# A change to a kernel

A Trainium2 kernel in raw Bass. Each change is traced through the code before it is run; then its result is given, and at the end why.

## The inputs

From the reference program:

~~~python
D_MODEL = 2048
BATCH = 1
SEQ = 256
DEPTH = 1
HEAD_DIM = 128
MIX_WIDTH = D_MODEL
A_HEADS = MIX_WIDTH // (2 * HEAD_DIM)
B_HEADS = MIX_WIDTH // (2 * HEAD_DIM)
A_WIDTH = A_HEADS * HEAD_DIM
B_WIDTH = B_HEADS * HEAD_DIM
DIFF_DIM = HEAD_DIM // 2
IN_WIDTH = 3 * A_WIDTH + 3 * B_WIDTH
DILATED_CONFIGS = ((128, 1), (512, 4), (2048, 16))
ROPE_THETA = 500000.0
ROPE_FRACTION = 4
D_FF = ((-(-8 * D_MODEL // 3) + 255) // 256) * 256
Q_BLOCK = 128
RMS_EPS = 1e-6
SUBLN_EPS = 1e-5
NEG_INF = -1e30
FOX_HEADS = 8
FOX_HD = 128
FOX_WIDTH = FOX_HEADS * FOX_HD
MLSTM_HEADS = 4
MLSTM_DQK = 128
MLSTM_DV = 256
MLSTM_QK_WIDTH = MLSTM_HEADS * MLSTM_DQK
MLSTM_V_WIDTH = MLSTM_HEADS * MLSTM_DV
MLSTM_CHUNK = 64
D_FF_2 = 5632
CONV_W = 3
EPS = 1e-6
OFF_FQ = 0
OFF_FK = OFF_FQ + FOX_WIDTH
OFF_FV = OFF_FK + FOX_WIDTH
OFF_FF = OFF_FV + FOX_WIDTH
OFF_MQ = OFF_FF + FOX_HEADS
OFF_MK = OFF_MQ + MLSTM_QK_WIDTH
OFF_MV = OFF_MK + MLSTM_QK_WIDTH
OFF_MO = OFF_MV + MLSTM_V_WIDTH
def setup_inputs(seed=0):
    out = dict(first_inputs(seed))
    for name, value in second_inputs(seed + 1).items():
        if name != "x":
            out[name + "_2"] = value
    return out
def setup_inputs(seed=0):
    import zlib
    import numpy as np
    out = dict(_drawn_inputs(seed))
    spreads = {}
    factors = {'lambda_qk': 8.0,
     'subln': 3.917,
     'norm_ffn': 3.302,
     'q_norm_g_2': 4.08,
     'k_norm_g_2': 3.201,
     'm_i_bias_2': 64.0,
     'conv_b_2': 4.135}
    for name, (base, spread) in spreads.items():
        noise = np.random.default_rng([zlib.crc32(name.encode()), seed]).standard_normal(out[name].shape)
        drawn = base * np.exp(spread * noise) if base else spread * noise
        out[name] = __import__('jax').numpy.asarray(drawn.astype(out[name].dtype))
    for name, factor in factors.items():
        out[name] = (out[name] * factor).astype(out[name].dtype)
    return out
~~~

## The kernel

This version passes the check below. Parts that the changes do not touch are left out, as marked.

~~~python
from contextlib import ExitStack
import math
import concourse.bass as bass
from concourse import mybir
F32 = mybir.dt.float32
F32R = mybir.dt.float32r
ALU = mybir.AluOpType
ACT = mybir.ActivationFunctionType
X = mybir.AxisListType.X
P = 128
D = 2048
S = 256
NT = S // P
KT = D // P
HEADS = 8
M_HEADS = 4
M_DV = 256
HALF = HEADS * P
FF = 5632
# ... lines 20 to 24 left out
UK = 2
W = 512
NS = 4
WH = 384
C3 = 3 * HALF
THIRDS = (2048, 2048, FF - 4096)
OFF_GATES_F = C3
OFF_M = OFF_GATES_F + HEADS
# ... lines 33 to 35 left out
NG = HEADS + 2 * M_HEADS
# ... lines 37 to 39 left out
CONV_T = 2 * FF // P
def plan():
    phases, unit, by_act, by_dve = {}, 0, 0, 0
# ... lines 43 to 45 left out
        unit, by_act, by_dve = unit + units, by_act + act, by_dve + dve
    def ffn(name):
        for t, width in enumerate(THIRDS):
            n = width // W
            add(f"{name}_up{t}", 16 * n, 0, 4 * n)
            add(f"{name}_down{t}", 4 * (width // (UK * P)), 0, 8)
# ... lines 52 to 65 left out
PH = plan()
# ... lines 67 to 74 left out
START_BANKS = (4, 5, 6, 7, 2, 3, 4, 5)
FREE = 3
def at(i, c, step):
    return c if i is None else i * step + c
class Head:
    def __init__(self, i, first, per):
        self.i, self.first, self.per = i, first, per
# ... lines 82 to 110 left out
        self.y_lo = one("y_lo")
def two_blocks(nc, a, out):
    ctx = ExitStack()
    with ctx:
        def sb(name, shape, dt=F32):
            return ctx.enter_context(nc.sbuf_tensor(name, [P, *shape], dt))
        def sem(name):
            return ctx.enter_context(nc.semaphore(name))
        x = sb("x", [NT, D])
        xT_hi, xT_lo = sb("xT_hi", [KT * S], F32R), sb("xT_lo", [KT * S], F32R)
        yT_hi, yT_lo = sb("yT_hi", [KT * S], F32R), sb("yT_lo", [KT * S], F32R)
        raw = [sb(f"raw{j}", [UK, W]) for j in range(NS)]
        w_hi = [sb(f"w_hi{j}", [UK, W], F32R) for j in range(NS)]
# ... lines 124 to 129 stand in the diff
        rope_b = sb("rope_b", [2, NT * 4, 16])
        gain = sb("gain", [N_GAIN])
# ... lines 132 to 161 left out
        ps = [ctx.enter_context(nc.psum_tensor(f"ps{j}", [P, W], F32)) for j in range(8)]
# ... lines 163 to 171 left out
        tanh_z = tiles4(z2f[:, 4 * S:8 * S], S)
        tok_gate = z1f[:, 8 * (S + PAD):8 * (S + PAD) + NT * W].rearrange("p (t n) -> p t n", t=NT)
# ... lines 174 to 179 stand in the diff
        ga_buf = [[z2[:, 0, 0:W], z2[:, 1, 0:W]], [z2[:, 0, HALF:HALF + W], z2[:, 0, 2 * HALF:2 * HALF + W]],
                  [z1f[:, NT * (D + W):][:, t * W:(t + 1) * W] for t in range(NT)], [gm_buf[:, t, :] for t in range(NT)]]
# ... lines 182 to 186 left out
        raw_landed = [sem(f"raw_landed{j}") for j in range(NS)]
        hi_ready, lo_ready = sem("hi_ready"), sem("lo_ready")
        slot_used = sem("slot_used")
        by_act, by_dve = sem("evac_by_act"), sem("evac_by_dve")
        x_landed = [sem(f"x_landed{j}") for j in range(4)]
        rows_landed, ident_landed = sem("rows_landed"), sem("ident_landed")
# ... lines 193 to 195 left out
        kt_T, kt_hi, kt_lo = sem("kt_T"), sem("kt_hi"), sem("kt_lo")
        x_sq, part_sq, ss_ready = sem("x_sq"), sem("part_sq"), sem("ss_ready")
        ms_ready, rstd_ready, norm1_step = sem("ms_ready"), sem("rstd_ready"), sem("norm1_step")
        x_kept, fresh_ready = sem("x_kept"), sem("fresh_ready")
        lam_step, lam_exp, lam_ready = sem("lam_step"), sem("lam_exp"), sem("lam_ready")
        r_diag, r_bc_T, r_bc_ready = sem("r_diag"), sem("r_bc_T"), sem("r_bc_ready")
        ffn_scale, tok_tanh_ready, tok_T, tok_hi, tok_lo = (sem(n) for n in (
            "ffn_scale", "tok_tanh_ready", "tok_T", "tok_hi", "tok_lo"))
        tanh_ready, silu_step, act_hi, act_lo = sem("tanh_ready"), sem("silu_step"), sem("act_hi"), sem("act_lo")
        conv_start, conv_step, pad_set = sem("conv_start"), sem("conv_step"), sem("pad_set")
        gate_hi, gate_lo = sem("gate_hi"), sem("gate_lo")
        gates_done, gates_evac, gates_step, gates_act, log_f = (sem(n) for n in (
            "gates_done", "gates_evac", "gates_step", "gates_act", "log_f"))
        cum_done, cum_read, decay_ready = sem("cum_done"), sem("cum_read"), sem("decay_ready")
# ... lines 210 to 215 stand in the diff
        hm = HeadSems(sem, "mlstm", ("rope",))
        hf = HeadSems(sem, "fox", ("rope", "row_max", "coef", "mixed"))
        block = ctx.enter_context(nc.Block())
        ds = bass.ds
        def rows(w, k0=0, k1=None):
            r = w[k0:w.shape[0] if k1 is None else k1].rearrange("(u k p) n -> u p k n", k=UK, p=P)
            return [r[j] for j in range(r.shape[0])]
        def nothing(u):
# ... lines 224 to 226 left out
        def evac_free(sem_, name, col, i, g):
            return sem_, at(i, FREE + PH[name][col] + 2 * g - 2, 4)
        BY_ACT, BY_DVE = 1, 2
        SUMMED = {base: PH[name][BY_DVE] for base, name in ((KT, "out_a"), (2 * KT, "ffn1_down2"), (4 * KT, "out2"))}
        CAUSAL_COLS = ((0, 0, P), (1, P, S))
        @block.sync
        def _(sp):
# ... lines 234 to 240 left out
            def load(n, i, step, src, width):
                sp.wait_ge(lo_ready, at(i, n + 1, step))
                sp.dma_start(raw[n % NS][:, :, 0:width], src).then_inc(raw_landed[n % NS], 16)
            def heads_turn(name, i, c0, behind=None):
                cols = a["w_in"][0][:, c0:c0 + C3].rearrange("(u k p) (c n) -> u k p c n", k=UK, p=P, c=3)
                n = PH[name][0]
                for g in range(2):
                    for u in range(8):
                        src = [cols[u][k][:, :, ds(at(i, g * P, 2 * P), P)] for k in range(UK)]
                        sp.wait_ge(lo_ready, at(i, n + 1, 16))
                        for k in range(UK):
                            sp.dma_start(raw[n % NS][:, k, 0:WH].rearrange("p (c n) -> p c n", c=3), src[k])\
                              .then_inc(raw_landed[n % NS], 16)
# ... lines 254 to 271 stand in the diff
            late = G_SUBLN - G_FFN
            small += [(gain_rows[late:late + 1, 1, :], a["subln"]), (gain_rows[late + 1:late + 2, 1, :], a["q_norm_g_2"]),
# ... lines 274 to 295 left out
            for i in range(2):
                for j in range(8):
                    n = PH["out_b"][0] + j
                    src, c = rows(w_out, HALF, D)[j % 4], (2 * i + j // 4) * W
                    if n < N_SPLIT and i == 0:
                        sp.wait_ge(lo_ready, n + 1)
                        for k in range(UK):
# ... lines 303 to 330 stand in the diff
                sp.wait_ge(by_dve, FREE + PH["ffn2_down2"][BY_DVE] + 2 * g + 2)
                sp.dma_start(out_v[:, :, cols], x[:, :, cols]).then_inc(stored, 16)
            sp.wait_ge(stored, 16 * 4)
        @block.tensor
        def _(pe):
            def by_token(acc, src, kt, n, k, width, first, last):
                hi, lo = src
                for t in range(NT):
# ... lines 339 to 342 left out
                    mm = pe.matmul(o, lo[:, q], w_hi[n % NS][:, k, 0:width], start=False, stop=last)
                return mm
            def by_feature(acc, src, kt, n, k, first, last):
                hi, lo = (v[:, kt * S:(kt + 1) * S] for v in src)
                for f in range(4):
# ... lines 348 to 351 left out
                    mm = pe.matmul(o, w_lo[n % NS][:, k, c], hi, start=False, stop=last and f % 2 == 1)
                return mm
            def group(name, i, step, g, units, src, kt0, free, width=W, feature=False, ready=None, behind=nothing, u0=None, also=None):
# ... lines 355 to 358 left out
                for u in range(units):
# ... lines 360 to 363 left out
                    for k in range(UK):
                        j = u * UK + k
                        if feature:
                            mm = by_feature(pair[g], src, kt0 + j, n, k, j == 0, j == units * UK - 1)
                        else:
                            mm = by_token(pair[g], src, kt0 + j, n, k, width, j == 0, j == units * UK - 1)
                    mm.then_inc(slot_used, 1)
                    behind(u0 + u)
            def tiles_ready(base):
                return lambda u: pe.wait_ge(kt_lo, base + UK * (u + 1))
# ... lines 374 to 465 left out
            def small_T():
# ... lines 467 to 470 left out
                for j in range(4):
                    mm = pe.transpose(ps[5][:, j * CONV_T:(j + 1) * CONV_T], conv_rows[:, j, :], ident[0:CONV_T, 0:CONV_T])
                mm.then_inc(rows_T, 1)
            xT, yT = (xT_hi, xT_lo), (yT_hi, yT_lo)
            def behind(u):
                if u < 6:
                    start_more(2 + u)
                if u == 8:
                    small_T()
                if u == 10:
                    pe.wait_ge(gain_ready, 3)
                diff_head(u - 10, Head(0, 0, 0))
            heads_turn("in_b", 0, behind, tiles_ready(0))
            with pe.Fori(1, 4) as i:
                def behind(u):
                    diff_head(u + 6, Head(i, -2, 2))
                    diff_head(u - 2, Head(i, -1, 2))
                    diff_head(u - 10, Head(i, 0, 2))
                heads_turn("in_b", i, behind)
            def behind(u):
                diff_head(u + 6, Head(0, 6, 0))
                diff_head(u - 2, Head(0, 7, 0))
                dil_head(u - 10, Head(0, 0, 0))
            heads_turn("in_a", 0, behind)
            with pe.Fori(1, 4) as i:
                def behind(u):
                    dil_head(u + 6, Head(i, -2, 2))
                    dil_head(u - 2, Head(i, -1, 2))
                    dil_head(u - 10, Head(i, 0, 2))
                heads_turn("in_a", i, behind)
            def behind(u):
                dil_head(u + 6, Head(0, 6, 0))
                dil_head(u, Head(0, 7, 0), LAST_DIL_STEPS)
            pe.wait_ge(by_act, FREE + PH["out_b"][BY_ACT] - 2)
            pe.wait_ge(hb.y_lo, FREE + HEADS)
            for i in range(2):
# ... lines 507 to 545 stand in the diff
                for t, width in enumerate(THIRDS):
                    up, down, n_fg, units = f"ffn1_up{t}", f"ffn1_down{t}", width // W, width // (UK * P)
                    def up_turn(i, behind):
# ... lines 549 to 566 stand in the diff
                        residual(down, units, yT, 0, 2 * KT, ready=act_ready, first=first)
                    else:
                        for i in range(2):
                            for g in range(2):
                                group(down, i, 2 * units, g, units, yT, 0, evac_free(by_dve, down, BY_DVE, i, g), ready=act_ready,
                                      behind=first if i == 0 else nothing)
                    fg0 += n_fg
# ... lines 574 to 580 stand in the diff
                    group("in_m", i, 16, g, 8, xT, 0, evac_free(by_act, "in_m", BY_ACT, i, g), ready=tiles_ready(2 * KT),
                          also=(by_dve, FREE + PH["in_m"][BY_DVE]) if g else None, behind=behind if i == 0 else nothing)
            def gates():
                pe.wait_ge(gate_lo, 1)
                o = ps[4][0:NG, 0:S]
                for kt in range(KT):
# ... lines 587 to 589 left out
                    mm = pe.matmul(o, gate_w_lo[:, kt, :], xT_hi[:, c], start=False, stop=kt == KT - 1)
                mm.then_inc(gates_done, 1)
            def gates_back():
                pe.wait_ge(gates_copied, 1)
                for t in range(NT):
                    mm = pe.transpose(ps[5][:, t * NG:(t + 1) * NG], gates_T[:, t * P:(t + 1) * P], ident[0:NG, 0:NG])
# ... lines 596 to 601 left out
            def behind(u):
                if u == 0:
                    gates()
                if u == 3:
                    gates_back()
                if u == 8:
                    cumulate()
# ... lines 609 to 636 left out
            def fox_head(u, h, at_units):
# ... lines 638 to 640 left out
                if u == u_scores:
                    pe.wait_ge(hf.qkT, h.upto(2))
                    pe.wait_ge(diag_ready, h.upto(2, 2 * M_HEADS + 2))
                    for t, c, n in CAUSAL_COLS:
                        pe.matmul(ps[6][:, c:c + n], qkT[:, 0, t * P:(t + 1) * P], qkT[:, 1, 0:n], start=True, stop=False)
                        for kt in range(t + 1):
                            mm = pe.matmul(ps[6][:, c + kt * P:c + (kt + 1) * P], ones[:], diag[:, kt, :],
# ... lines 648 to 657 left out
            with pe.Fori(0, 4) as i:
                def behind(u):
                    fox_head(u, Head(i, 0, 1), FOX_M_STEPS)
                group("gate_m", i, 12, 0, 8, xT, 0, (by_act, at(i, FREE + PH["gate_m"][BY_ACT] - 2, 2)), behind=behind,
                      also=(hf.y_lo, Head(i, 0, 1).num(1, FREE)))
                group("gate_m", i, 12, 1, 4, yT, HEADS, (by_dve, at(i, FREE + PH["gate_m"][BY_DVE], 2)), behind=behind, u0=8)
            pe.wait_ge(by_act, FREE + PH["gate_a"][BY_ACT])
            with pe.Fori(0, 2) as i:
                def behind(u):
                    for g in range(2):
                        fox_head(u - 8 * g, Head(i, M_HEADS + g, 2), FOX_A_STEPS)
                for g in range(2):
# ... lines 670 to 679 stand in the diff
                    mm = pe.matmul(ps[4][:, t * P:(t + 1) * P], ones[:], diag[:, t, :], start=True, stop=True)
                mm.then_inc(r_bc_T, 1)
            def ffn2():
                fg0 = 0
                for t, width in enumerate(THIRDS):
                    up, down, n_fg, units = f"ffn2_up{t}", f"ffn2_down{t}", width // W, width // (UK * P)
                    def up_turn(i, behind=nothing):
                        for g in range(2):
# ... lines 688 to 694 stand in the diff
                    if t == 0:
                        up_turn(0, behind)
                    with pe.Fori(1 if t == 0 else 0, n_fg) as i:
                        up_turn(i)
                    def act_ready(u, f=fg0):
# ... lines 700 to 706 left out
        def _(act):
# ... lines 708 to 713 left out
            def turn(name, i, units, behind=nothing, width=W, ahead=True):
                for u in range(units):
                    if ahead or u + NS < units:
                        split(PH[name][0] + NS + u, i, units, width if u + NS < units else W)
                    behind(u)
# ... lines 719 to 804 left out
            turn("in_b", 0, 16, behind, WH)
            with act.Fori(1, 4) as i:
                def behind(u):
                    diff_head(u + 6, Head(i, -2, 2))
                    diff_head(u - 2, Head(i, -1, 2))
                    diff_head(u - 10, Head(i, 0, 2))
# ... lines 811 to 816 stand in the diff
                dil_head(u - 10, Head(0, 0, 0))
                heads_out(u, "in_a", 0, z2)
            turn("in_a", 0, 16, behind, WH)
            with act.Fori(1, 4) as i:
                def behind(u):
                    dil_head(u + 6, Head(i, -2, 2))
                    dil_head(u - 2, Head(i, -1, 2))
                    dil_head(u - 10, Head(i, 0, 2))
                    heads_out(u, "in_a", i, z2)
                turn("in_a", i, 16, behind, WH)
            def behind(u):
                dil_head(u + 6, Head(0, 6, 0))
                dil_head(u, Head(0, 7, 0), LAST_DIL_STEPS)
            turn("out_b", 0, 8, behind)
            turn("out_b", 1, 8)
            def row_squares(name, q, e):
                act.wait_ge(by_dve, FREE + PH[name][BY_DVE] + 2 * q + 2)
                for t in range(NT):
                    act.wait_ge(part_sq, FREE + 8 * e + 2 * q + t)
                    nc.scalar.activation(junk[:], fresh[q % 2][:, t, :], ACT.Square, accum_out=part_ss[:, t, q:q + 1]).then_inc(part_sq, 1)
            def x_hi(q, base, dst, gain0):
                for j in range(4):
                    kt = 4 * q + j
                    act.wait_ge(kt_T, (base + kt) // 2 + 1)
                    scale = 0.5 if gain0 is None else gain[:, gain0 + kt:gain0 + kt + 1]
                    nc.scalar.activation(dst[:, kt * S:(kt + 1) * S], ps[4 + 2 * (q % 2) + j // 2][:, j % 2 * S:(j % 2 + 1) * S],
                                         ACT.Copy, scale=scale).then_inc(kt_hi, 1)
            def residual(name, units, base, dst, gain0, e=None, also=nothing):
                for i in range(2):
# ... lines 846 to 854 stand in the diff
                                row_squares(name, 2 * i + g, e)
                    turn(name, i, 2 * units, behind)
            residual("out_a", 4, KT, xT_hi, G_FFN, 0)
            def ffn1():
                fg0 = 0
                for t, width in enumerate(THIRDS):
                    up, down, n_fg, units = f"ffn1_up{t}", f"ffn1_down{t}", width // W, width // (UK * P)
                    def gate_tanh(i):
                        act.wait_ge(ffn_scale, 1)
                        act.wait_ge(*multiplied(up, i, 8, 16))
                        for tt in range(NT):
                            nc.scalar.activation(tok_tanh[:, tt, :], pair[0][tt][:], ACT.Tanh, scale=half_r[:, tt:tt + 1]).then_inc(tok_tanh_ready, 1)
                    def hi_part(fg, i):
                        act.wait_ge(tok_T, at(i, fg + 1, 1))
# ... lines 869 to 875 stand in the diff
                    turn(up, 0, 16, behind)
                    with act.Fori(1, n_fg) as i:
                        def behind(u):
                            if u == 2:
                                hi_part(fg0 - 1, i)
                            if u == 8:
                                gate_tanh(i)
                        turn(up, i, 16, behind)
                    def first(u):
# ... lines 885 to 892 left out
            ffn1()
            def m_out(u, i, scales, func):
                for g in range(2):
                    if u == (8 if g == 0 else 15):
                        evac("in_m", i, g, z1, at(i, g * W, 2 * W), W, scales, func)
            def behind(u):
# ... lines 899 to 905 stand in the diff
                        act.wait_ge(x2_ready, t + 1)
                        squares_of_x(t, sq_out1)
                if u == 7:
                    act.wait_ge(rstd_ready, 4)
                m_out(u, 0, rstd2, ACT.Copy)
            turn("in_m", 0, 16, behind)
            turn("in_m", 1, 16, lambda u: m_out(u, 1, rstd2, ACT.Copy))
            def gates_copy():
                act.wait_ge(gates_done, 1)
                nc.scalar.activation(gates_T, ps[4][0:NG, 0:S], ACT.Copy).then_inc(gates_copied, 1)
# ... lines 916 to 924 left out
            def behind(u):
                if u == 2:
                    gates_copy()
                if u == 3:
                    gates_out()
                if u == 5:
                    softplus()
                m_out(u, 2, half_rstd2, ACT.Tanh)
# ... lines 933 to 975 left out
            with act.Fori(0, 4) as i:
                def behind(u):
                    fox_head(u, Head(i, 0, 1), FOX_M_STEPS)
                    if u == 7:
                        act.wait_ge(by_dve, at(i, FREE + PH["gate_m"][BY_DVE], 2))
                        evac("gate_m", i, 0, gm_buf, 0, W, half_rstd2, ACT.Tanh, 12)
                turn("gate_m", i, 12, behind)
            act.wait_ge(by_dve, FREE + PH["gate_a"][BY_DVE])
            for i in range(2):
                def behind(u):
                    for g in range(2):
                        fox_head(u - 8 * g, Head(i, M_HEADS + g, 2), FOX_A_STEPS)
                        if u == 8 * g + 7:
                            evac("gate_a", i, g, ga_buf[2 * i + g], 0, W, half_rstd2, ACT.Tanh)
# ... lines 990 to 996 stand in the diff
                fg0 = 0
                for t, width in enumerate(THIRDS):
                    up, down, n_fg, units = f"ffn2_up{t}", f"ffn2_down{t}", width // W, width // (UK * P)
                    def gate_tanh(i):
                        act.wait_ge(conv_step, at(i, 16 * fg0 + 8, 16))
                        nc.scalar.activation(tanh_z, gate_z, ACT.Tanh, scale=0.5).then_inc(tanh_ready, 1)
                    def first_tap(i, g, u, z):
                        act.wait_ge(by_dve, at(i, FREE + PH[up][BY_DVE] + 2 * g + 2, 4))
# ... lines 1005 to 1008 left out
                    def hi_part(i):
                        act.wait_ge(silu_step, at(i, 2 * (fg0 + 1), 2))
                        nc.scalar.activation(tiles4(xT_hi[:, ds(at(i, 0, 4 * S), 4 * S)], S), up_z, ACT.Copy, scale=0.5).then_inc(act_hi, 1)
                    def own(u, i):
                        if u == 7:
                            first_tap(i, 0, gate_u, gate_z)
                        if u == 10:
                            gate_tanh(i)
# ... lines 1017 to 1023 stand in the diff
                    with act.Fori(1, n_fg) as i:
                        def behind(u):
                            if u == 0:
                                hi_part(i - 1)
                            own(u, i)
                        turn(up, i, 16, behind)
                    def behind(u):
                        if u == 0:
                            hi_part(n_fg - 1)
# ... lines 1033 to 1037 left out
        def _(dve):
# ... lines 1039 to 1045 left out
            def turn(name, i, units, behind=nothing, width=W, ahead=True, before=nothing):
                for u in range(units):
                    before(u)
                    if ahead or u + NS < units:
                        split(PH[name][0] + NS + u, i, units, width if u + NS < units else W)
                    behind(u)
# ... lines 1052 to 1134 left out
            def behind(u):
                if u < NS:
                    start_tiles(NS + u)
                if u == 8:
                    parameters()
                if u == 10:
                    more_parameters()
                diff_head(u - 10, Head(0, 0, 0))
            turn("in_b", 0, 16, behind, WH)
            with dve.Fori(1, 4) as i:
                def behind(u):
                    diff_head(u + 6, Head(i, -2, 2))
                    diff_head(u - 2, Head(i, -1, 2))
                    diff_head(u - 10, Head(i, 0, 2))
                turn("in_b", i, 16, behind, WH)
            def behind(u):
                diff_head(u + 6, Head(0, 6, 0))
                diff_head(u - 2, Head(0, 7, 0))
                dil_head(u - 10, Head(0, 0, 0))
            turn("in_a", 0, 16, behind, WH)
            with dve.Fori(1, 4) as i:
                def behind(u):
                    dil_head(u + 6, Head(i, -2, 2))
                    dil_head(u - 2, Head(i, -1, 2))
                    dil_head(u - 10, Head(i, 0, 2))
# ... lines 1160 to 1166 left out
                def behind(u):
                    if i == 0:
                        dil_head(u + 6, Head(0, 6, 0))
                        dil_head(u, Head(0, 7, 0), LAST_DIL_STEPS)
                    for g in range(2):
                        if u == 4 * g + 3:
                            add_in_place("out_b", i, g, 4)
                turn("out_b", i, 8, behind)
            def add_fresh(name, q, units, e):
# ... lines 1176 to 1179 left out
                for t in range(NT):
                    v.tensor_tensor(fresh[g][:, t, :], x[:, t, q * W:(q + 1) * W], pair[g][t][:], ALU.add).then_inc(by_dve, 1)
            def x_lo(q, base, hi, lo, gain0):
                for j in range(4):
                    kt = 4 * q + j
                    dve.wait_ge(kt_hi, base + kt // 2 * 2 + 2)
# ... lines 1186 to 1189 left out
            def residual(name, units, base, hi, lo, gain0, add, also=nothing):
                for i in range(2):
# ... lines 1192 to 1200 stand in the diff
                                add(2 * i + g)
                    turn(name, i, 2 * units, behind)
# ... lines 1203 to 1205 left out
            residual("out_a", 4, KT, xT_hi, xT_lo, G_FFN, lambda q: add_fresh("out_a", q, 4, 0))
            def ffn1():
                fg0 = 0
                for t, width in enumerate(THIRDS):
                    up, down, n_fg, units = f"ffn1_up{t}", f"ffn1_down{t}", width // W, width // (UK * P)
                    def gate(i):
                        dve.wait_ge(tok_tanh_ready, at(i, 2 * fg0 + 2, 2))
                        for tt in range(NT):
                            v.scalar_tensor_tensor(tok_gate[:, tt, :], tok_tanh[:, tt, :], 1.0, pair[0][tt][:], ALU.add, ALU.mult).then_inc(by_dve, 1)
                    def product(i):
                        dve.wait_ge(ffn_scale, 2)
                        dve.wait_ge(by_dve, at(i, FREE + PH[up][BY_DVE] + 2, 4))
                        dve.wait_ge(*multiplied(up, i, 16, 16))
                        for tt in range(NT):
                            v.scalar_tensor_tensor(tok_act[:, tt, :], tok_gate[:, tt, :], half_r_sq[:, tt:tt + 1], pair[1][tt][:],
                                                   ALU.mult, ALU.mult).then_inc(by_dve, 1)
                    def lo_part(fg, i):
                        dve.wait_ge(tok_hi, at(i, 2 * fg + 2, 2))
                        for b in range(2):
                            c = ds(at(i, (2 * b - 4) * S, 4 * S), 2 * S)
                            v.tensor_tensor(yT_lo[:, c], ps[4 + b][:], f32(yT_hi[:, c]), ALU.subtract).then_inc(tok_lo, 1)
                    def own(u, i):
                        if u == 9:
                            gate(i)
# ... lines 1230 to 1236 stand in the diff
                    turn(up, 0, 16, behind)
                    with dve.Fori(1, n_fg) as i:
                        def behind(u):
                            if u == 2:
                                lo_part(fg0 - 1, i)
                            own(u, i)
                        turn(up, i, 16, behind)
                    def first(u):
# ... lines 1245 to 1250 left out
                    else:
                        for i in range(2):
                            def behind(u):
                                if i == 0:
                                    first(u)
                                for g in range(2):
                                    if u == (g + 1) * units - 1:
                                        add_in_place(down, i, g, units)
                            turn(down, i, 2 * units, behind)
# ... lines 1260 to 1266 stand in the diff
                    dve.wait_ge(gate_hi, 1)
                    v.tensor_tensor(gate_w_lo[:], gate_w[:], f32(gate_w_hi[:]), ALU.subtract).then_inc(gate_lo, 1)
# ... lines 1269 to 1292 left out
            def behind(u):
                if u == 4:
                    gates_bias()
                if u == 6:
                    log_sigmoid()
                if u == 8:
                    decays()
# ... lines 1300 to 1336 left out
                def behind(u):
                    u_y = MLSTM_STEPS[-1]
                    if u == 0:
                        decay_diag()
                    if u == 3:
                        decay_max()
                    if u == 5:
                        weigh()
                    if u == u_y - 2:
                        result()
                    if u == u_y:
                        y_lo(hm, h, ps[4], 0, HEADS, 2, lambda e: gain[:, ds(h.num(2, G_M + e), 1)])
# ... lines 1349 to 1371 left out
                def behind(u):
                    fox_head(u, Head(i, 0, 1), FOX_M_STEPS)
                    if u == 11:
                        dve.wait_ge(*multiplied("gate_m", i, 12, 12))
                        dve.wait_ge(by_act, at(i, FREE + PH["gate_m"][BY_ACT] + 2, 2))
                        for t in range(NT):
                            v.scalar_tensor_tensor(merged[:, t, ds(i * W, W)], gm_buf[:, t, :], 1.0, pair[1][t][:], ALU.add, ALU.mult).then_inc(by_dve, 1)
                turn("gate_m", i, 12, behind)
            with dve.Fori(0, 2) as i:
                def behind(u):
                    for g in range(2):
                        fox_head(u - 8 * g, Head(i, M_HEADS + g, 2), FOX_A_STEPS)
                turn("gate_a", i, 16, behind)
            def merge_a(q):
                i, g = q // 2, q % 2
                dve.wait_ge(by_act, FREE + PH["gate_a"][BY_ACT] + 2 * q + 2)
                dve.wait_ge(*multiplied("proj_a", i, 4 * (g + 1), 8))
                for t in range(NT):
                    v.scalar_tensor_tensor(fresh[g][:, t, :], ga_buf[q][t], 1.0, pair[g][t][:], ALU.add, ALU.mult).then_inc(by_dve, 1)
                for t in range(NT):
                    dve.wait_ge(by_dve, FREE + PH["proj_a"][BY_DVE] + 2 * q + t + 1)
# ... lines 1393 to 1399 stand in the diff
                v.memset(u[:, :, 0:PAD], 0.0).then_inc(pad_set, 1)
            dve.wait_ge(pad_set, 2)
            def ffn2():
                r_both = r_bc.unsqueeze(1).to_broadcast([P, 2, S])
                def rstd_diag():
                    dve.wait_ge(rstd_ready, 5)
                    for t in range(NT):
                        v.tensor_scalar(diag[:, t, :], ident[:], rstd[:, t:t + 1], None, ALU.mult).then_inc(r_diag, 1)
# ... lines 1408 to 1411 left out
                fg0 = 0
                for t, width in enumerate(THIRDS):
                    up, down, n_fg, units = f"ffn2_up{t}", f"ffn2_down{t}", width // W, width // (UK * P)
# ... lines 1415 to 1442 left out
                    def own(u, i):
# ... lines 1444 to 1451 left out
                        if u == 15:
                            convolve(i, 1, up_u, up_z, 1)
                            convolve(i, 1, up_u, up_z, 2)
# ... lines 1455 to 1461 stand in the diff
                                rstd_diag()
                            if u == 5:
                                copy_r()
                        own(u, 0)
                    turn(up, 0, 16, behind, before=lambda u: before(u, 0))
                    with dve.Fori(1, n_fg) as i:
                        def behind(u):
                            if u == 0:
                                act_lo_part(i - 1)
                            own(u, i)
                        turn(up, i, 16, behind, before=lambda u: before(u, i))
                    for i in range(2):
                        def behind(u):
                            if u == 0 and i == 0:
                                act_lo_part(n_fg - 1)
                                if t == 0:
                                    dve.wait_ge(x_kept, FREE + 12)
                            for g in range(2):
                                if u == (g + 1) * units - 1:
                                    add_in_place(down, i, g, units)
# ... lines 1482 to 1615 left out
~~~

## The check

Each version is built for the chip and then run in the instruction-level simulator with its race detector on. The run must end, and the outputs must be finite and agree with the reference within bounds. A version can fail by a data race, a semaphore race, a deadlock, NaN or inf, wrong values, a read of memory that it has not written, or a refusal by the build. The simulator fills memory that was never written with NaN and refuses most reads of bytes that still belong to an earlier tile.

## Change 1, to the kernel above

~~~diff
--- before.py
+++ after.py
@@ -124,6 +124,7 @@
         w_lo = [sb(f"w_lo{j}", [UK, W], F32R) for j in range(NS)]
         z1, z2 = sb("z1", [NT, C3]), sb("z2", [NT, C3])
         ident, tri, ones = sb("ident", [P]), sb("tri", [P]), sb("ones", [P])
+        ident_r = sb("ident_r", [P], F32R)
         causal = sb("causal", [3 * P])
         ln_count = sb("ln_count", [NT * S])
         rope_a = sb("rope_a", [2, NT * 2, 32])
@@ -174,6 +175,8 @@
         tok_act = z2f[:, 0:NT * W].rearrange("p (t n) -> p t n", t=NT)
         tok_tanh = z2f[:, NT * W:2 * NT * W].rearrange("p (t n) -> p t n", t=NT)
         gain_final_bc = z2f[:, 8 * S:8 * S + D]
+        def quarter(v, c0):
+            return v[:, c0:c0 + NT * W].rearrange("p (t n) -> p t n", t=NT)
         fresh = [z2f[:, 2 * D + g * NT * W:2 * D + (g + 1) * NT * W].rearrange("p (t n) -> p t n", t=NT) for g in range(2)]
         merged = z1f[:, 0:NT * D].rearrange("p (t n) -> p t n", t=NT)
         gm_buf = z1f[:, NT * D:NT * (D + W)].rearrange("p (t n) -> p t n", t=NT)
@@ -210,6 +213,7 @@
         diag_ready, decay_bc, den_part, floor_ready = sem("diag_ready"), sem("decay_bc"), sem("den_part"), sem("floor_ready")
         norm_step, gates_copied = sem("norm_step"), sem("gates_copied")
         x2_ready, warm = sem("x2_ready"), sem("warm")
+        x_moved, act_moved = [sem(f"x_moved{j}") for j in range(2)], sem("act_moved")
         stored = sem("stored")
         hb = HeadSems(sem, "diff", ("masked", "raw_max"))
         ha = HeadSems(sem, "dil", ("raw_max", "coef", "mixed", "sq", "ms", "rstd"))
@@ -254,18 +258,41 @@
                         n += 1
                         if behind:
                             behind(8 * g + u)
-            def stream(name, loops, parts):
+            def stream(name, loops, parts, behind=None):
                 step = sum(len(units) for units, _, _ in parts)
-                with sp.Fori(0, loops) as i:
+                def turn(i, then=None):
                     n = PH[name][0]
                     for units, col, width in parts:
                         c = col(i)
                         for u in units:
                             src = u[:, :, ds(c, width)]
                             load(n, i, step, src, width)
+                            if then:
+                                then(n - PH[name][0])
                             n += 1
-            def pairs(name, loops, units, c0, width):
-                stream(name, loops, [(units, lambda i, g=g: i * (2 * width) + (c0 + g * width), width) for g in range(2)])
+                if behind:
+                    for i in range(loops):
+                        turn(i, lambda u, i=i: behind(i * step + u))
+                else:
+                    with sp.Fori(0, loops) as i:
+                        turn(i)
+            def pairs(name, loops, units, c0, width, behind=None):
+                stream(name, loops, [(units, lambda i, g=g: i * (2 * width) + (c0 + g * width), width) for g in range(2)], behind)
+            def move_x(q, base, summed=None):
+                sem_, c0 = summed or (by_dve, FREE + SUMMED[base])
+                sp.wait_ge(sem_, c0 + 2 * q + 2)
+                dst = (yT_lo if base == 4 * KT else xT_lo)[:, q * NT * W:(q + 1) * NT * W].bitcast(F32)
+                sp.dma_start(dst.rearrange("p (t n) -> p t n", t=NT), fresh[q % 2]).then_inc(x_moved[q % 2], 16)
+            def moving(units, base, summed=None):
+                def in_stage(u):
+                    for q in range(4):
+                        if u == (q + 1) * units + 7:
+                            move_x(q, base, summed)
+                return in_stage, lambda u: in_stage(4 * units + u)
+            def move_act(up, i):
+                sp.wait_ge(by_dve, at(i, FREE + PH[up][BY_DVE], 4))
+                dst = yT_lo[:, 12 * S:16 * S].bitcast(F32)
+                sp.dma_start(dst.rearrange("p (t n) -> p t n", t=NT), tok_act).then_inc(act_moved, 16)
             w_in, w_out, w_in2 = a["w_in"][0], a["w_out"][0], a["w_in_2"][0]
             small = [(gain_rows[j * KT:(j + 1) * KT, 1, :], (a[name] if name == "norm_final" else a[name][0]).rearrange("(k c) -> k c", c=P))
                      for j, name in enumerate(("norm_ffn", "norm_final", "norm1_g_2", "norm2_g_2"))]
@@ -303,28 +330,46 @@
                             sp.dma_start(raw[n % NS][:, k, :], src[:, k, c:c + W]).then_inc(raw_landed[n % NS], 16)
                     else:
                         load(n, i, 8, src[:, :, c:c + W], W)
-            pairs("out_a", 2, rows(w_out, 0, HALF), 0, W)
+            own, after_out_a = moving(4, KT)
+            pairs("out_a", 2, rows(w_out, 0, HALF), 0, W, own)
             with nc.allow_non_contiguous_dma("a few gate columns"):
                 for c, off, n in ((0, OFF_GATES_F, HEADS), (HEADS, OFF_GATES_IF, 2 * M_HEADS)):
                     sp.dma_start(gate_w[:, :, c:c + n], w_in2[:, off:off + n].rearrange("(k p) n -> p k n", p=P))\
                       .then_inc(gate_w_landed, 16)
-            def ffn(name, w_gate, w_up, up0, w_down):
+            def ffn(name, w_gate, w_up, up0, w_down, at_up=None, at_down=None):
                 f0 = 0
                 for t, width in enumerate(THIRDS):
                     stream(f"{name}_up{t}", width // W, [
-                        (rows(w_gate), lambda i: i * W + f0, W), (rows(w_up), lambda i: i * W + (up0 + f0), W)])
-                    pairs(f"{name}_down{t}", 2, rows(w_down, f0, f0 + width), 0, W)
+                        (rows(w_gate), lambda i: i * W + f0, W), (rows(w_up), lambda i: i * W + (up0 + f0), W)],
+                           at_up and (lambda u: at_up(t, u)))
+                    pairs(f"{name}_down{t}", 2, rows(w_down, f0, f0 + width), 0, W, at_down and (lambda u: at_down(t, u)))
                     f0 += width
-            ffn("ffn1", a["w_gate"][0], a["w_up"][0], 0, a["w_down"][0])
+            own, after_ffn1 = moving(6, 2 * KT)
+            def at_up(t, u):
+                if t == 0:
+                    after_out_a(u)
+                if u > 16 and u % 16 == 7:
+                    move_act(f"ffn1_up{t}", u // 16)
+            def at_down(t, u):
+                if u == 7:
+                    move_act(f"ffn1_up{t}", THIRDS[t] // W)
+                if t == 2:
+                    own(u)
+            ffn("ffn1", a["w_gate"][0], a["w_up"][0], 0, a["w_down"][0], at_up, at_down)
             sp.dma_start(gain_final_bc, a["norm_final"].partition_broadcast(P)).then_inc(final_landed, 16)
-            pairs("in_m", 3, rows(w_in2), OFF_M, W)
+            pairs("in_m", 3, rows(w_in2), OFF_M, W, after_ffn1)
             pairs("in_f", 4, rows(w_in2), 0, WH)
             stream("gate_m", 4, [(rows(w_in2), lambda i: i * W + OFF_GM, W),
                                  (rows(a["w_proj_m_2"][0]), lambda i: (i + 1) * W - W, W)])
             pairs("gate_a", 2, rows(w_in2), OFF_GA, W)
-            pairs("proj_a", 2, rows(a["w_proj_a_2"][0]), 0, W)
-            pairs("out2", 2, rows(a["w_out_2"][0]), 0, W)
-            ffn("ffn2", a["w_up_2"][0], a["w_up_2"][0], FF, a["w_down_2"][0])
+            own, after_proj = moving(4, 3 * KT, (fresh_ready, 0))
+            pairs("proj_a", 2, rows(a["w_proj_a_2"][0]), 0, W, own)
+            own, after_out2 = moving(8, 4 * KT)
+            def at_out2(u):
+                after_proj(u)
+                own(u)
+            pairs("out2", 2, rows(a["w_out_2"][0]), 0, W, at_out2)
+            ffn("ffn2", a["w_up_2"][0], a["w_up_2"][0], FF, a["w_down_2"][0], lambda t, u: after_out2(u) if t == 0 else None)
             out_v = out[0].rearrange("(t p) n -> p t n", p=P)
             for g in range(4):
                 cols = slice(g * W, (g + 1) * W)
@@ -507,39 +552,40 @@
                 for g in range(2):
                     group("out_b", i, 8, g, 4, yT, HEADS, evac_free(by_dve, "out_b", BY_DVE, i, g),
                           behind=behind if i == 0 else nothing, also=(by_act, FREE + PH["out_b"][BY_ACT]) if g else None)
-            def turn_x(q, base, summed=None):
-                sem_, c0 = summed or (by_dve, FREE + SUMMED[base])
-                pe.wait_ge(sem_, c0 + 2 * q + 2)
+            def turn_x(q, base):
+                pe.wait_ge(x_moved[q % 2], 16 * (2 * (base // KT - 1) + q // 2 + 1))
                 pe.wait_ge(kt_lo, base + 4 * q - 4)
+                moved = quarter(yT_lo if base == 4 * KT else xT_lo, q * NT * W)
                 for b in range(2):
                     for c in range(2):
                         for t in range(NT):
                             kt = 2 * b + c
-                            mm = pe.transpose(ps[4 + 2 * (q % 2) + b][:, c * S + t * P:c * S + (t + 1) * P],
-                                              fresh[q % 2][:, t, kt * P:(kt + 1) * P], ident[:])
+                            out_ = ps[4 + 2 * (q % 2) + b][:, c * S + t * P:c * S + (t + 1) * P]
+                            mm = pe.transpose(out_.bitcast(F32R), moved[:, t, kt * P:(kt + 1) * P], ident_r[:])
                     mm.then_inc(kt_T, 1)
-            def residual(name, units, src, kt0, base, summed=None, last=None, ready=None, also=None, first=nothing):
+            def residual(name, units, src, kt0, base, last=None, ready=None, also=None, first=nothing):
                 for i in range(2):
                     def behind(u):
                         if i == 0:
                             first(u)
-                        if u == 1 and i == 0 and last:
-                            turn_x(3, *last)
-                        if u == 1 and i == 1:
-                            turn_x(1, base, summed)
-                        if u == units + 1:
-                            turn_x(2 * i, base, summed)
+                        if u == 2 and i == 0 and last:
+                            turn_x(3, last)
+                        if u == 2 and i == 1:
+                            turn_x(1, base)
+                        if u == units + 2:
+                            turn_x(2 * i, base)
                     for g in range(2):
                         group(name, i, 2 * units, g, units, src, kt0, evac_free(by_dve, name, BY_DVE, i, g),
                               ready=ready, behind=behind, also=also if g else None)
             residual("out_a", 4, yT, 0, KT, ready=lambda u: pe.wait_ge(ha.y_lo, FREE + UK * (u + 1)))
-            def turn_act(up, fg, i):
-                pe.wait_ge(by_dve, at(i, FREE + PH[up][BY_DVE], 4))
+            def turn_act(fg, i):
+                pe.wait_ge(act_moved, at(i, 16 * (fg + 1), 16))
                 pe.wait_ge(tok_lo, at(i, FREE + 2 * fg, 2))
+                moved = quarter(yT_lo, 12 * S)
                 for f in range(4):
                     for t in range(NT):
-                        mm = pe.transpose(ps[4 + f // 2][:, f % 2 * S + t * P:f % 2 * S + (t + 1) * P],
-                                          tok_act[:, t, f * P:(f + 1) * P], ident[:])
+                        out_ = ps[4 + f // 2][:, f % 2 * S + t * P:f % 2 * S + (t + 1) * P]
+                        mm = pe.transpose(out_.bitcast(F32R), moved[:, t, f * P:(f + 1) * P], ident_r[:])
                 mm.then_inc(tok_T, 1)
             def ffn1():
                 fg0 = 0
@@ -549,18 +595,18 @@
                         for g in range(2):
                             group(up, i, 16, g, 8, xT, 0, evac_free(by_dve, up, BY_DVE, i, g), ready=tiles_ready(KT), behind=behind)
                     def behind(u):
-                        if u == 1 and t == 0:
+                        if u == 2 and t == 0:
                             turn_x(3, KT)
                     up_turn(0, behind)
                     with pe.Fori(1, n_fg) as i:
                         def behind(u):
-                            if u == 1:
-                                turn_act(up, fg0 - 1, i)
+                            if u == 2:
+                                turn_act(fg0 - 1, i)
                         up_turn(i, behind)
                     def first(u):
-                        if u == 1:
+                        if u == 2:
                             pe.wait_ge(by_dve, FREE + PH[down][BY_DVE])
-                            turn_act(up, fg0 - 1, n_fg)
+                            turn_act(fg0 - 1, n_fg)
                     def act_ready(u):
                         pe.wait_ge(tok_lo, FREE + 2 * (fg0 + u // 2 + 1))
                     if t == 2:
@@ -574,7 +620,7 @@
             ffn1()
             pe.wait_ge(by_dve, FREE + PH["in_m"][BY_DVE] - 2)
             def behind(u):
-                if u == 1:
+                if u == 2:
                     turn_x(3, 2 * KT)
             for i in range(2):
                 for g in range(2):
@@ -670,10 +716,9 @@
                     group("gate_a", i, 16, g, 8, xT, 0, evac_free(by_act, "gate_a", BY_ACT, i, g), behind=behind,
                           also=(by_dve, FREE + PH["gate_a"][BY_DVE]) if g else None)
             pe.wait_ge(by_act, FREE + PH["proj_a"][BY_ACT] - 2)
-            merge = 3 * KT, (fresh_ready, 0)
-            residual("proj_a", 4, yT, 0, *merge, ready=lambda u: pe.wait_ge(hf.y_lo, FREE + UK * (u + 1)),
+            residual("proj_a", 4, yT, 0, 3 * KT, ready=lambda u: pe.wait_ge(hf.y_lo, FREE + UK * (u + 1)),
                      also=(by_act, FREE + PH["proj_a"][BY_ACT]))
-            residual("out2", 8, xT, 0, 4 * KT, last=merge, ready=tiles_ready(3 * KT))
+            residual("out2", 8, xT, 0, 4 * KT, last=3 * KT, ready=tiles_ready(3 * KT))
             def broadcast_rstd():
                 pe.wait_ge(r_diag, 2)
                 for t in range(NT):
@@ -688,7 +733,7 @@
                             group(up, i, 16, g, 8, yT, 0, evac_free(by_dve, up, BY_DVE, i, g), feature=True,
                                   ready=tiles_ready(4 * KT), behind=behind)
                     def behind(u):
-                        if u == 1:
+                        if u == 2:
                             turn_x(3, 4 * KT)
                         if u == 4:
                             broadcast_rstd()
@@ -811,6 +856,7 @@
                     heads_out(u, "in_b", i, z1)
                 turn("in_b", i, 16, behind, WH)
             act.wait_ge(gain_ready, 3)
+            nc.scalar.activation(ident_r[:], ident[:], ACT.Copy).then_inc(warm, 1)
             def behind(u):
                 diff_head(u + 6, Head(0, 6, 0))
                 diff_head(u - 2, Head(0, 7, 0))
@@ -846,9 +892,9 @@
                     def behind(u):
                         if i == 0:
                             also(u)
-                        if u == 1 and i == 1:
+                        if u == 2 and i == 1:
                             x_hi(1, base, dst, gain0)
-                        if u == units + 1:
+                        if u == units + 2:
                             x_hi(2 * i, base, dst, gain0)
                         for g in range(2):
                             if u == (g + 1) * units - 1 and e is not None:
@@ -869,7 +915,7 @@
                         for b in range(2):
                             nc.scalar.activation(yT_hi[:, ds(at(i, (2 * b - 4) * S, 4 * S), 2 * S)], ps[4 + b][:], ACT.Copy).then_inc(tok_hi, 1)
                     def behind(u):
-                        if u == 1 and t == 0:
+                        if u == 2 and t == 0:
                             x_hi(3, KT, xT_hi, G_FFN)
                         if u == 8:
                             gate_tanh(0)
@@ -899,7 +945,7 @@
                 if u == 0:
                     act.wait_ge(gate_w_landed, 32)
                     nc.scalar.activation(gate_w_hi[:], gate_w[:], ACT.Copy).then_inc(gate_hi, 1)
-                if u == 1:
+                if u == 2:
                     x_hi(3, 2 * KT, xT_hi, G_NORM1)
                 for t in range(NT):
                     if u == 4 + 2 * t:
@@ -990,7 +1036,7 @@
                 turn("gate_a", i, 16, behind)
             residual("proj_a", 4, 3 * KT, xT_hi, None)
             def behind(u):
-                if u == 1:
+                if u == 2:
                     x_hi(3, 3 * KT, xT_hi, None)
             residual("out2", 8, 4 * KT, yT_hi, G_NORM2, 2, also=behind)
             def ffn2():
@@ -1017,7 +1063,7 @@
                         if u == 15:
                             first_tap(i, 1, up_u, up_z)
                     def behind(u):
-                        if u == 1 and t == 0:
+                        if u == 2 and t == 0:
                             x_hi(3, 4 * KT, yT_hi, G_NORM2)
                         own(u, 0)
                     turn(up, 0, 16, behind)
@@ -1192,9 +1238,9 @@
                     def behind(u):
                         if i == 0:
                             also(u)
-                        if u == 1 and i == 1:
+                        if u == 2 and i == 1:
                             x_lo(1, base, hi, lo, gain0)
-                        if u == units + 1:
+                        if u == units + 2:
                             x_lo(2 * i, base, hi, lo, gain0)
                         for g in range(2):
                             if u == (g + 1) * units - 1:
@@ -1230,7 +1276,7 @@
                         if u == 15:
                             product(i)
                     def behind(u):
-                        if u == 1 and t == 0:
+                        if u == 2 and t == 0:
                             x_lo(3, KT, xT_hi, xT_lo, G_FFN)
                             sum_squares(0)
                         own(u, 0)
@@ -1260,7 +1306,7 @@
                     fg0 += n_fg
             ffn1()
             def behind(u):
-                if u == 1:
+                if u == 2:
                     x_lo(3, 2 * KT, xT_hi, xT_lo, G_NORM1)
                     sum_squares(1)
                 if u == 2:
@@ -1393,7 +1439,7 @@
                     v.tensor_tensor(fresh[g][:, t, :], fresh[g][:, t, :], merged[:, t, q * W:(q + 1) * W], ALU.add).then_inc(fresh_ready, 1)
             residual("proj_a", 4, 3 * KT, xT_hi, xT_lo, None, merge_a)
             def behind(u):
-                if u == 1:
+                if u == 2:
                     x_lo(3, 3 * KT, xT_hi, xT_lo, None)
             residual("out2", 8, 4 * KT, yT_hi, yT_lo, G_NORM2, lambda q: add_fresh("out2", q, 8, 2), also=behind)
             for u in (gate_u, up_u):
@@ -1455,7 +1501,7 @@
                             product(i)
                     def behind(u):
                         if t == 0:
-                            if u == 1:
+                            if u == 2:
                                 x_lo(3, 4 * KT, yT_hi, yT_lo, G_NORM2)
                                 sum_squares(2)
                             if u == 3:
~~~

### Trace

1. The diff, in order.
- New `ident_r` [P] F32R, 512 bytes per partition; helper `quarter`, a t-major view of NT*W = 1024 columns.
- New semaphores `x_moved[0..1]`, `act_moved`.
- SP: `stream`/`pairs` can unroll with a callback; `move_x` copies `fresh[q % 2]` into quarter q of `xT_lo` (`yT_lo` at base 4*KT); `move_act` copies `tok_act` into `yT_lo[:, 12*S:16*S]`.
- SP callers: out_a, ffn1, in_m, proj_a, out2, ffn2.
- PE: `turn_x` and `turn_act` transpose the copies as F32R with `ident_r`, into bitcast PSUM banks 4 to 7 and 4 to 5, one unit later.
- ACT: writes `ident_r`, increments `warm`; `x_hi` one unit later. DVE: `x_lo` one unit later.

2. `ident_r`: is it written before its first read? ACT writes it before its in_a turns. PE reaches out_a only behind `pe.wait_ge(by_act, FREE + PH["out_b"][BY_ACT] - 2)`, which later ACT evacuations raise, and ACT is strict FIFO. The source `ident` was used by PE before the parameters that ACT awaits in `act.wait_ge(gain_ready, 3)`. Ordered. Uses of `warm` are in left-out lines; nothing is concluded from it.

3. Operand rules. The copy's destination is `.bitcast(F32)` and `fresh` is F32, so the SP queue sees no cast; the DMA page ties casts to GpSimd, with a float32r destination always casting. The bitcast avoids that. Transposes have F32R input, identity and output, 4-byte elements, in one bank each: `c * S + t * P` reaches 384 + 128 = 512 columns. Nothing printed makes the build refuse these.

4. SP waiting: can it starve the loads? For out_a, units = 4, and q = 0 moves at u = 11, after load 11. It waits for `by_dve` two beyond the name's start, which DVE produces in `behind(3)`. At that position the split is of unit NS + 3 = 7, whose load is already issued. The `x_lo` that follows sits at position 6, whose split uses unit 10, also loaded. q = 1 moves at u = 15, q = 2 at 19 in the up0 stream, q = 3 at 23, where `after_out_a(u)` maps u = 7 to 23; q = 2 lands at u = 3. PE's `turn_x(3, KT)` at u = 2 of up0 needs units up to 2 only, and SP at u = 7 has loaded beyond them. No cycle in this stage; in ffn1's down2 with units 6, q = 0 at u = 13, DVE's add at u = 5 splits unit 9: the same distance.

5. Counts. `x_moved[q % 2]` is awaited at `16 * (2 * (base // KT - 1) + q // 2 + 1)`: base KT gives 16, 16, 32, 32; base 2*KT gives 48, 48, 64, 64; base 4*KT ends at 128. Each pair receives two moves per stage, so the numbers agree. Can q = 0 and q = 2 be in flight together on one semaphore? q = 2 waits for the DVE sum that follows multiplications placed after `turn_x(0)`, which itself waited for 16. Thus no mixed increments.

6. `move_act`: fg = 0 awaits 16, and the copy fills columns 3072 to 4095 of `yT_lo`. `turn_act` issues all eight transposes and increments `tok_T` once, on the last. ACT waits for `tok_T`, DVE for `tok_hi`, and only then does `lo_part` write `yT_lo`. For the fourth group it writes columns 12*S to 16*S, the copy's own bytes, after every read of them. With n_fg = 3 in the last third, `lo_part` ends at column 12*S. For the next third, the copy follows `product`, which waits for PE units issued behind the previous down turn. Closed.

7. `move_x` shares bytes with the lo tiles as well: is every transpose finished before `x_lo` overwrites its input? Take base = KT, q = 0. The copy puts `fresh[0][:, t, n]` at column `t * 512 + n`. `turn_x` runs in two halves:
- b = 0 reads kt = 0, 1: columns 0 to 255 (t = 0) and 512 to 767 (t = 1), then `mm.then_inc(kt_T, 1)`.
- b = 1 reads kt = 2, 3: columns 256 to 511 (t = 0) and 768 to 1023 (t = 1), then the second increment.

The lo tiles occupy S = 256 columns each, as `by_feature` slices `v[:, kt * S:(kt + 1) * S]`: tile 0 is 0 to 255, tile 1 is 256 to 511, tile 2 is 512 to 767, tile 3 is 768 to 1023. Tile 1 therefore lies exactly over the t = 0 input of the b = 1 transposes.

8. What does DVE await before writing tile 1? `dve.wait_ge(kt_hi, base + kt // 2 * 2 + 2)` with kt = 1 gives base + 2. ACT raises `kt_hi` to base + 2 with tiles 0 and 1, each under `act.wait_ge(kt_T, (base + kt) // 2 + 1)`, which is base/2 + 1: the b = 0 half alone. So the chain is PE b = 0, ACT tiles 0 and 1, DVE tiles 0 and 1. The increment of the b = 1 half appears only in the wait for tiles 2 and 3.

PE's four b = 1 transposes are issued after the first increment and have no link to DVE's second write. In-order completion on PE does not help, since the increment DVE inherits sits on an earlier transpose. PE in turn waits for nothing from DVE between the halves. Read of columns 256 to 511 and their overwrite are unordered. Tiles 0, 2 and 3 are safe: tiles 2 and 3 await the second half, and tile 0 covers columns read by the first.

9. Does anything printed supply the missing edge? `x_lo`'s lines 1186 to 1189, which hold the write itself, are left out, so its destination is taken from the readers' slices. The printed wait was enough while transposes read `fresh`, since it guarded the PSUM bank only. The diff alters `x_lo`'s calls, not its body. The unit shift moves all three engines alike and places no wait between b = 1 and tile 1.

The overlap repeats for q = 1, 2, 3 and for bases 2*KT, 3*KT (`xT_lo`) and 4*KT (`yT_lo`). In typical timing the b = 1 transposes are likely to finish first, because two ACT instructions and one DVE instruction stand between, so values may well be right; the order is nevertheless not enforced.

10. Remaining places. Could a copy overwrite lo tiles still in use? At base 2*KT, the adds follow down2 multiplications, after all reads of `xT` by the up turns; at 4*KT, `yT` was last read by proj_a. `fresh` reuse in `merge_a` at q = 2 waits for `multiplied("proj_a", 1, 4, 8)`, after `turn_x(0)`, so after the copy. These are ordered.

11. Weighing: one fault stands, the write of lo tile 4q+1 against PE's b = 1 read of the same columns, first met at out_a q = 0. It is an unordered pair on every run, though its timing may hide wrong numbers. No build refusal, hang or count fault was found. The forecast is a data race in SBUF, reported by the detector on `xT_lo`; the doubt lies in the unseen body of `x_lo`.

Verdict before the run: it fails with a data race (chance of passing: 14 in 100).

### Result

The version failed with a data race.

~~~text
RaceCondition: Single-core race (core 0)
WRITE(xT_lo) without proper synchronization with prior op READ(xT_lo) which is PE instruction #2127, but this WRITE is only synchronized with PE instructions through #2126.
Prior Instruction I-4126 :  PE Matmult out=[dt.float32r@ps5_set:[[512, 128], [1, 128]]] in=[dt.float32r@ident_r_set:[[128, 128], [1, 128]], dt.float32r@xT_lo_set+256:[[4096, 128], [1, 128]]] start_tensor_calc=True stop_tensor_calc=True is_transpose=True tile_size=(128, 128) tile_position=(0, 0) 
Current Instruction I-16240 : DVE TensorScalarPtr wait:S[kt_hi]>=18 out=[dt.float32r@xT_lo_set+256:[[4096, 128], [1, 256]]] in=[dt.float32@ps4_set+256:[[512, 128], [1, 256]], dt.float32@gain_set+17:[[91, 128], [1, 1]], dt.float32@xT_hi_set+256:[[4096, 128], [1, 256]]] op0=AluOpType.mult reverse0=False op1=AluOpType.subtract reverse1=False apply_transpose=False is_tensor_scalar_addr=False is_scalar_tensor_tensor=True is_tensor_tensor_scan=False negate_second_output=False  update:S[kt_lo]++1
~~~

## Trying a fix

Steps 7 and 8 found it: `kt_hi>=18` covers only b = 0, and DVE writes tile 1 at `xT_lo+256`, which PE #2127, the first b = 1 transpose, reads. `x_lo` must await both `kt_T` increments, which mends every quarter, base and both destinations.

~~~diff
--- before.py
+++ after.py
@@ -1227,4 +1227,5 @@
                     v.tensor_tensor(fresh[g][:, t, :], x[:, t, q * W:(q + 1) * W], pair[g][t][:], ALU.add).then_inc(by_dve, 1)
             def x_lo(q, base, hi, lo, gain0):
+                dve.wait_ge(kt_T, (base + 4 * q + 4) // 2)
                 for j in range(4):
                     kt = 4 * q + j
~~~

For base 16 and q = 0 the new wait is `kt_T` at 10, the count that ACT awaits for tiles 2 and 3, so every transpose of a quarter ends before its first lo write. PE waits for no DVE write between the halves, so no cycle arises, and later `kt_T` increments come in PE order. The risk is a hidden second fault: the unseen uses of `warm`, or values after the F32R transposes. Passing is likelier than not. Chance of passing: 77 in 100.

The patched version passed the check.

The pass confirms that awaiting both `kt_T` increments closes the race, and no second fault showed, `warm` and the F32R values included; the patched version was not run on a chip. It cures the fault, with a little spare order: tile 0 now also waits for the b = 1 transposes, so that overlap is given up. The same wait placed before tile 1's write alone should do. All of change 1 stays.

## Why change 1 failed

The deciding rule, from the code and the message, is that an engine's write must be ordered after another engine's last read of its bytes. An increment on an earlier PE transpose says nothing of the later ones. Before change 1 the transposes read `fresh`, which `x_lo` does not overwrite, so the wait on `kt_hi` had none of their reads to cover; it covered the inputs of `x_lo`, the PSUM data and the hi tile that ACT writes.

On a chip, the PE reads would likely finish first, behind two ACT and one DVE instructions, but nothing enforces it; damage is not run.

The trace in hindsight. The forecast was right, and steps 7 and 8 decided it. The message bears out the first quarter of out_a as the place. It settles step 9's doubt over the left-out body of `x_lo`: its destination there is `xT_lo`. Step 9 is wrong in one clause, that the wait guarded the PSUM bank only: the reported DVE instruction also reads `xT_hi_set+256`, which ACT writes before it raises `kt_hi`. The forecast does not turn on that clause. The copy, transpose and `ident_r` operands of step 3 were built, as the run reached the race check. Step 2 left `warm` open for left-out lines; the patched version's pass settles that only for the simulator. No second fault was named.

To carry over. When an engine's input is moved into a buffer that its consumers later overwrite, map each partial semaphore increment to the columns read before it, and check that no write released by that increment touches columns still to be read, unless another wait covers those reads.
